# A change to a kernel

A Trainium2 kernel in Tile. Each change is traced through the code before it is run; then its result is given, and at the end why.

## The inputs

From the reference program:

~~~python
D_MODEL = 1024
BATCH = 1
SEQ = 1024
DEPTH = 1
GRID_W = 64
CTX_LEN = 256
EPS = 1e-6
RET_HEADS = 4
RET_QK_DIM = 128
RET_V_DIM = 256
RET_QK_WIDTH = RET_HEADS * RET_QK_DIM
RET_V_WIDTH = RET_HEADS * RET_V_DIM
RET_CHUNK = 128
ROPE_BASE = 10000.0
HY_WIDTH = 512
HY_SHORT = 3
HY_POS_DIM = 33
HY_BANDS = (HY_POS_DIM - 1) // 2
HY_FFN = 64
HY_DECAY_TARGET = 1e-2
HY_FAST_PCT = 0.3
HY_SLOW_PCT = 1.5
N_GROUPS = 4
EXPERTS_PER_GROUP = 8
N_EXPERTS = N_GROUPS * EXPERTS_PER_GROUP
TOP_K = 2
EXPERT_HIDDEN = 512
MOE_BLOCK = 128
IN_WIDTH = 2 * RET_QK_WIDTH + 2 * RET_V_WIDTH + 3 * HY_WIDTH + 2 * D_MODEL
IN_SPLITS = (RET_QK_WIDTH, 2 * RET_QK_WIDTH, 2 * RET_QK_WIDTH + RET_V_WIDTH, 2 * RET_QK_WIDTH + 2 * RET_V_WIDTH, 2 * RET_QK_WIDTH + 2 * RET_V_WIDTH + 3 * HY_WIDTH, 2 * RET_QK_WIDTH + 2 * RET_V_WIDTH + 3 * HY_WIDTH + D_MODEL)
MLA_HEADS = 8
QK_NOPE = 64
QK_ROPE = 32
V_DIM = 64
Q_LORA = 384
KV_LORA = 256
Q_BLOCK = 128
MLA_OUT = MLA_HEADS * V_DIM
def setup_inputs(seed=0):
    out = dict(first_inputs(seed))
    for name, value in second_inputs(seed + 1).items():
        if name != "x":
            out[name + "_2"] = value
    return out
def setup_inputs(seed=0):
    import zlib
    import numpy as np
    out = dict(_drawn_inputs(seed))
    spreads = {}
    factors = {'hy_conv_b': 4.084,
     'hy_ffn_b1': 6.079,
     'hy_ffn_freq': 5.954,
     'hy_ffn_b2': 4.314,
     'router_group_b': 4.868,
     'router_expert_b': 4.748,
     'q_norm_g_2': 8.0,
     'kv_norm_g_2': 4.656,
     'k_k_2': 39.064,
     'k_a_2': 3.049,
     'lnx_g_2': 20.345,
     'lnx_b_2': 44.181,
     'gate_b_2': 6.03,
     'router_group_b_2': 12.191,
     'router_expert_b_2': 16.449,
     'norm_final_g_2': 7.869,
     'norm_ffn_g_2': 5.235}
    for name, (base, spread) in spreads.items():
        noise = np.random.default_rng([zlib.crc32(name.encode()), seed]).standard_normal(out[name].shape)
        drawn = base * np.exp(spread * noise) if base else spread * noise
        out[name] = jnp.asarray(drawn.astype(out[name].dtype))
    for name, factor in factors.items():
        out[name] = (out[name] * factor).astype(out[name].dtype)
    return out
~~~

## The kernel

This version passes the check below. Parts that the changes do not touch are left out, as marked.

~~~python
import math
from contextlib import ExitStack
import numpy as np
import concourse.bass as bass
import concourse.tile as tile
from concourse import mybir
from concourse.masks import make_identity
F32 = mybir.dt.float32
F32R = mybir.dt.float32r
BF = mybir.dt.bfloat16
I32 = mybir.dt.int32
U32 = mybir.dt.uint32
AF = mybir.ActivationFunctionType
OP = mybir.AluOpType
PSUM = bass.MemoryType.PSUM
DRAM = bass.MemoryType.DRAM
P = 128
S = 1024
D = 1024
# ... lines 20 to 23 left out
def dram(t, offset, ap):
    return bass.AP(tensor=t.tensor, offset=t.offset + offset, ap=ap)
class Kern:
    def __init__(self, ctx, tc, I, out, dbg=None):
        self.ctx, self.tc, self.nc, self.I, self.out, self.dbg = ctx, tc, tc.nc, I, out, dbg or {}
        nc = self.nc
        self.const = ctx.enter_context(tc.tile_pool(name="const", bufs=1))
        self.dr = ctx.enter_context(tc.tile_pool(name="dr", bufs=1, space=DRAM))
        self.ident = self.const.tile([P, P], F32, name="ident")
        make_identity(nc, self.ident)
# ... lines 34 to 37 left out
    def split(self, src, hi, lo, lo_eng=None, hi_eng=None):
        nc = self.nc
        if hi_eng is None:
            nc.scalar.activation(hi, src, AF.Copy)
# ... lines 42 to 49 left out
    def load_w(self, pool, parts, kt, raw_bufs=2, bufs=12, half=4, eng=None, tag="", lazy=False, width=512, rpool=None, gain=None):
# ... lines 51 to 62 left out
        def one(i, r):
            with self.tc.high_priority():
# ... lines 65 to 68 left out
                else:
                    nc.scalar.activation(h, r, AF.Copy, scale=gain[:, i:i + 1])
                    nc.vector.scalar_tensor_tensor(l, r, gain[:, i:i + 1], h.bitcast(F32), op0=OP.mult, op1=OP.subtract)
            return h, l
        if lazy:
            return (one(i, r) for i, r in enumerate(raws))
        hl = [one(i, r) for i, r in enumerate(raws)]
        return [x[0] for x in hl], [x[1] for x in hl]
    def columns(self, pool, psum, items, name, eng=None):
# ... lines 78 to 81 left out
        for key, ap in items:
# ... lines 83 to 86 left out
            flat = dram(ap, 0, [[P, rows], [1, P]])
# ... lines 88 to 92 left out
        nc.tensor.transpose(pt[:, :P], st, self.ident)
# ... lines 94 to 96 left out
    def rstd(self, out, ss, n, tmp, eps=EPS):
# ... lines 98 to 101 left out
        nc.vector.reciprocal(out, t)
# ... lines 103 to 106 left out
    def ada_vec(self, pool, psum):
        nc, I = self.nc, self.I
        st = pool.tile([16, P], F32, name="cst", bufs=1)
        nc.sync.dma_start(st[0:8], dram(I["c"], 0, [[P, 8], [1, P]]))
        nc.sync.dma_start(st[8:16], dram(I["c_ctx"], 0, [[P, 8], [1, P]]))
        pt = psum.tile([P, 512], F32, name="pc", tag="pt")
        nc.tensor.transpose(pt[:, :16], st, self.ident[:16, :16])
        self.silu_c = self.const.tile([P, 16], F32, name="silu_c")
        nc.scalar.activation(self.silu_c, pt[:, :16], AF.Silu)
    def ada_part(self, pool, psum, part, name, bufs=4):
# ... lines 117 to 119 left out
        bias = pool.tile([P, 512], F32, name="ada_bias", bufs=1)
        for r in range(4):
            nc.gpsimd.dma_start(bias[32 * r:32 * r + 2], dram(I["ada_b"], part * 2048 + r * 512, [[0, 2], [1, 512]]))
# ... lines 123 to 133 left out
        for r in range(4):
            nc.vector.tensor_tensor(a[32 * r:32 * r + 2], ps[32 * r:32 * r + 2], bias[32 * r:32 * r + 2], OP.add)
        return a
    def rows_T(self, pool, psum, row, ntile, A, B, hi, lo, name):
# ... lines 138 to 142 left out
        for m in range(ntile):
# ... lines 144 to 147 left out
            if m % g == g - 1:
# ... lines 149 to 152 left out
                for k in range(KT):
                    pt = psum.tile([P, 512], F32, name="ptr", tag="pt")
                    for i in range(g):
                        nc.tensor.transpose(pt[:, i * P:(i + 1) * P], xs[m0 + i][:, k * P:(k + 1) * P], self.ident)
                    sl = slice(m0 * P, (m + 1) * P)
                    t = pool.tile([P, 512], F32, name="tT", bufs=2)
                    nc.scalar.activation(t[:, :g * P], pt[:, :g * P], AF.Identity, scale=A[:, k:k + 1], bias=B[:, k:k + 1])
                    self.split(t[:, :g * P], hi[:, k, sl], lo[:, k, sl], hi_eng=nc.vector,
                               lo_eng=nc.gpsimd if k % 2 else None)
    def loaded_rows(self, pool, src, bufs=6, tag="xrow"):
# ... lines 163 to 167 left out
    def mix1_in(self, exz):
# ... lines 169 to 185 left out
        with tc.tile_pool(name="a1", bufs=2) as pool, tc.tile_pool(name="a1t", bufs=2, space=PSUM) as pst, \
# ... lines 187 to 193 left out
            def features(rp, order, one):
                for b0 in range(0, len(order), 4):
                    fs = order[b0:b0 + 4]
                    parts, i = [], 0
                    while i < 4:
                        n = 1
                        while i + n < 4 and fs[i + n] == fs[i] + n:
# ... lines 201 to 204 left out
                    for j, f in enumerate(fs):
                        js = slice(j * P, (j + 1) * P)
                        dst = one(f)
                        for t2 in range(2):
                            ps = psm.tile([P, 512], F32, name="ps")
                            sl = slice(t2 * 512, (t2 + 1) * 512)
# ... lines 211 to 214 left out
            def gate(f):
                bcol = col["g_b"][:, f:f + 1] if f < 8 else col["bT"][:, f - 8:f - 7]
                to = self.gT[f * P:(f + 1) * P] if f < 8 else self.gates[(f - 20) * P:(f - 19) * P]
                def put(ps, sl):
                    t = t512()
                    nc.scalar.activation(t, ps, AF.Silu if f < 8 else AF.Sigmoid, bias=bcol)
                    nc.gpsimd.dma_start(to[:, sl], t)
                return put
            with tc.tile_pool(name="a1r", bufs=2, side="right") as rp, tc.tile_pool(name="fl", bufs=1, side="right") as fp, \
                    tc.tile_pool(name="flm", bufs=2, space=PSUM) as psf:
                with tc.tile_pool(name="a1x", bufs=2) as xp:
# ... lines 226 to 233 left out
                    for j in range(4):
                        nc.tensor.transpose(pt[:, j * P:(j + 1) * P], a0[:, j * P:(j + 1) * P], self.ident)
# ... lines 236 to 247 left out
            with tc.tile_pool(name="a1v", bufs=2) as rp:
# ... lines 249 to 263 left out
                with tc.tile_pool(name="a1h", bufs=2) as hp:
                    x1f, vf = range(12, 16), range(16, 20)
                    x1 = [None]
                    def hy(f):
# ... lines 268 to 271 left out
                        def put(ps, sl):
                            nc.scalar.activation(ut[:, 1 + sl.start:1 + sl.stop], ps, AF.Identity,
                                                 bias=col["bT"][:, c:c + 1])
# ... lines 275 to 287 left out
                            if f in vf:
# ... lines 289 to 291 left out
                                for par in range(2):
                                    pt = pst.tile([P, 512], F32, name="ptz", tag="pt")
                                    for st in range(4):
                                        nc.tensor.transpose(pt[:, st * P:(st + 1) * P],
                                                            acc[:, 256 * st + par:256 * (st + 1):2], self.ident)
# ... lines 297 to 308 left out
    def qkv(self, wp, rp, qp, pst, psm, AB, hh, hl, t512):
# ... lines 310 to 312 left out
        for blk in (2, 3, 0, 1):
# ... lines 314 to 324 left out
            nc.gpsimd.dma_start(bb, dram(b_in, blk * 512, [[0, P], [1, 512]]))
            for m in range(NT + (2 if blk else 0)):
# ... lines 327 to 341 left out
                cosb = rope[:, m, 0, None, :].to_broadcast([P, 4, P])
# ... lines 343 to 347 left out
                for s_ in range(2):
                    for a_ in range(2):
                        nc.gpsimd.tensor_tensor(uv[:, :, a_, s_], tv[:, :, a_, 1 - s_],
                                                sn[:, a_, None, s_].to_broadcast([P, 4, 32]), OP.mult)
# ... lines 352 to 355 left out
                for hd in range(4):
                    nc.tensor.transpose(pt[:, hd * P:(hd + 1) * P], r[:, hd * P:(hd + 1) * P], self.ident)
                rT = t512()
                nc.scalar.activation(rT, pt, AF.Copy)
# ... lines 360 to 379 left out
    def filters(self, outer, psm):
        nc, tc, I = self.nc, self.tc, self.I
        filt = outer.tile([P, 8, 1024], F32, name="filt", bufs=1)
        with tc.tile_pool(name="fg", bufs=2, side="right") as pool:
            one = lambda shape, name: pool.tile(shape, F32, name=name, bufs=1)
            w1, w2, w3 = one([33, 64], "fw1"), one([64, 64], "fw2"), one([64, 1024], "fw3")
            cols = one([64, 8], "fcols")
            feats = one([33, S], "feats")
            nc.gpsimd.dma_start(feats, I["k_feats"])
            nc.gpsimd.dma_start(w1, I["hy_ffn_w1"][0])
            for i, n in enumerate(("hy_ffn_freq", "hy_ffn_b1", "hy_ffn_b2")):
                nc.gpsimd.dma_start(cols[:, i:i + 1], dram(I[n], 0, [[1, 64], [1, 1]]))
            nc.gpsimd.dma_start(w2, I["hy_ffn_w2"][0])
            nc.gpsimd.dma_start(w3, I["hy_ffn_w3"][0])
            tcol, delta = one([P, 8], "tcol"), one([P, 512], "delta")
            nc.gpsimd.dma_start(tcol, I["k_tcol"])
            nc.gpsimd.dma_start(delta, dram(I["k_delta"], 0, [[0, P], [1, 512]]))
            for i in (1, 2):
                nc.vector.tensor_tensor(cols[:, 2 + i:3 + i], cols[:, i:i + 1], cols[:, 0:1], OP.mult)
            hid = [one([64, S], f"hid{i}") for i in range(2)]
            for i in range(2):
                for t2 in range(2):
                    sl = slice(t2 * 512, (t2 + 1) * 512)
# ... lines 403 to 405 left out
            ones = one([P, P], "ones")
            nc.gpsimd.memset(ones, 1.0)
            l1 = [psm.tile([P, 512], F32, name="l1") for d in range(2)]
            for i in range(8):
                dec = pool.tile([P, 512], F32, name="dec")
                nc.scalar.activation(dec, delta, AF.Exp, scale=tcol[:, i:i + 1])
# ... lines 412 to 419 left out
            inv = one([P, 1024], "inv")
            for d in range(2):
                nc.vector.reciprocal(inv[:, d * 512:(d + 1) * 512], l1[d])
# ... lines 423 to 425 left out
    def filters_f(self, filt, psm):
        nc, tc, I = self.nc, self.tc, self.I
        self.Hf = self.scratch("Hf", [4, 512, 512])
        with tc.tile_pool(name="ff", bufs=2, side="right") as pool:
            one = lambda shape, name: pool.tile(shape, F32, name=name, bufs=1)
            for c in range(2):
                E = one([P, 4, 512], "Eev")
                for par in range(2):
# ... lines 434 to 446 left out
                    for f in range(4):
                        if par == 0:
                            nc.scalar.activation(E[:, f], acc[f], AF.Copy, scale=1.0 / 1024)
# ... lines 450 to 455 left out
    def hyena(self, zp, zh, zl, raws, exz, exm):
# ... lines 457 to 460 left out
        with tc.tile_pool(name="hyd", bufs=1) as pool, tc.tile_pool(name="hyp", bufs=1) as pp, tc.tile_pool(name="hym", bufs=8, space=PSUM) as psm:
# ... lines 462 to 473 left out
            with tc.tile_pool(name="hye", bufs=1) as ep:
                T = lambda: ep.tile([P, 512], F32, name="hyt512", bufs=7)
                for fg in ((0, 1), (2,), (3,)):
# ... lines 477 to 486 left out
                    for f in fg:
# ... lines 488 to 493 left out
                        for c in range(2):
                            e = T()
                            nc.scalar.activation(e, EO[f][c], AF.Copy)
# ... lines 497 to 536 left out
            for c in range(4):
                nc.scalar.activation(y1[:, c], ps1[c], AF.Copy)
# ... lines 539 to 555 left out
    def log_sigmoid(self, pool, out, x, n):
        nc = self.nc
        T = lambda nm: pool.tile([P, n], F32, name=nm, bufs=1)
        y, d, s2, p = T("ls_y"), T("ls_d"), T("ls_s2"), T("ls_p")
        nc.scalar.activation(y, x, AF.Abs)
        nc.scalar.activation(y, y, AF.Exp, scale=-1.0)
        nc.vector.tensor_scalar(d, y, 2.0, None, op0=OP.add)
        nc.vector.reciprocal(d, d)
# ... lines 564 to 572 left out
    def decays(self, cp, tp):
        nc, I = self.nc, self.I
        ks = 128.0 ** -0.5
        T = lambda shape, name, dt=F32: tp.tile(shape, dt, name=name)
        dl, lg = T([P, 8], "dl"), T([P, 8], "lg")
        nc.gpsimd.dma_start(dl, dram(I["ret_decay_logit"], 0, [[0, P], [1, 8]]))
# ... lines 579 to 599 left out
        nc.scalar.activation(gc, lg, AF.Exp, scale=128.0)
        Dm = cp.tile([P, 4, P], F32, name="Dm")
        dq = cp.tile([P, 8, P], F32, name="dq")
        for h in range(4):
            nc.vector.tensor_scalar(Dm[:, h], dpos, lg[:, h:h + 1], None, op0=OP.mult)
            nc.vector.scalar_tensor_tensor(Dm[:, h], dneg, lg[:, 4 + h:5 + h], Dm[:, h], op0=OP.mult, op1=OP.add)
            nc.scalar.activation(dq[:, h], rowf, AF.Exp, scale=lg[:, h:h + 1])
            nc.scalar.activation(dq[:, 4 + h], rowb, AF.Exp, scale=lg[:, 4 + h:5 + h])
# ... lines 608 to 610 left out
    def retention(self, pst):
# ... lines 612 to 614 left out
        with tc.tile_pool(name="rtc", bufs=1, side="right") as cp:
            with tc.tile_pool(name="rts", bufs=1, side="right") as tp:
                dk, gc, dq, Dm = self.decays(cp, tp)
            with tc.tile_pool(name="rt", bufs=1, side="right") as pool, \
                    tc.tile_pool(name="rtm", bufs=1, space=PSUM) as psm:
                for h in range(4):
# ... lines 621 to 631 left out
                    def decayed(d, k):
                        kd = pool.tile([P, 4, P], F32, name="kd", bufs=2)[:, :k.shape[1]]
                        nc.scalar.activation(kd, k, AF.Copy, scale=dk[:, 4 * d + h:4 * d + h + 1])
# ... lines 635 to 659 left out
                    for c0 in range(0, NC, 4):
                        qd = pool.tile([P, 2, 4, P], F32, name="qd")
                        for d in range(2):
                            nc.gpsimd.tensor_tensor(qd[:, d], qT[:, c0 * P:(c0 + 4) * P].rearrange("p (c i) -> p c i", c=4),
                                                    dq[:, 4 * d + h, None, :].to_broadcast([P, 4, P]), OP.mult)
# ... lines 665 to 669 left out
                        nc.vector.tensor_tensor(A, pa, Dm[:, h, None, :].to_broadcast([P, 4, P]), OP.mult)
# ... lines 671 to 681 left out
                    for t2 in range(2):
                        cs, sl = slice(4 * t2, 4 * t2 + 4), slice(t2 * 512, (t2 + 1) * 512)
                        nc.gpsimd.tensor_tensor(o[:, cs], o[:, cs], ss[:, 1, cs, None].to_broadcast([P, 4, 256]), OP.mult)
                        for v in range(2):
# ... lines 686 to 689 left out
                            for c in range(4):
                                nc.tensor.transpose(pt[:, c * P:(c + 1) * P], o[:, 4 * t2 + c, v * P:(v + 1) * P], self.ident)
                            nc.vector.tensor_tensor(g, g, pt, OP.mult)
                            nc.gpsimd.dma_start(self.rgT[f * P:(f + 1) * P, sl], g)
    def merge(self, wp, rpool, psm, gates, projs, mixed, tanh=False, order=(0, 1), bufs=12, late=False):
        nc = self.nc
        for b0 in range(0, KT, 4):
            ws = []
            def acts(k0, H, L, src, t2):
                if b0 == 0 and src is not None:
                    sl = slice(t2 * 512, (t2 + 1) * 512)
# ... lines 701 to 721 left out
            for t2 in range(2):
                sl = slice(t2 * 512, (t2 + 1) * 512)
# ... lines 724 to 739 left out
    def mix1(self, exp):
        nc, tc, I = self.nc, self.tc, self.I
        wr = self.wr
        with tc.tile_pool(name="mx", bufs=1, side="right") as mp:
            mixed = mp.tile([P, KT, S], F32, name="mixed")
            with tc.tile_pool(name="mw", bufs=2) as wp, tc.tile_pool(name="mwm", bufs=8, space=PSUM) as psm, \
                    tc.tile_pool(name="mg", bufs=1) as gp, tc.tile_pool(name="mh", bufs=1) as hp:
                hl = [[p.tile([P, kt, S], F32R, name=nm + x) for x in "hl"] for p, nm, kt in ((gp, "rg", 8), (hp, "hy", 4))]
# ... lines 748 to 805 left out
    def scales1(self, pool):
        nc, I = self.nc, self.I
        def row(dst, src):
            nc.gpsimd.dma_start(dst, dram(src, 0, [[0, P], [1, D]]))
            return dst
        one = lambda name: pool.tile([P, D], F32, name=name, bufs=1)
        gt1, sh2 = (row(one(n), self.ada[0, 2 * i:]) for i, n in enumerate(("gt1", "sh2")))
        sc2, self.gt2 = (row(t, self.ada[1, 2 * i:]) for i, t in enumerate((pool.tile([P, D], F32, name="t"), self.const.tile([P, D], F32, name="gt2"))))
        g2 = row(one("g2"), I["norm2_g"])
        nc.vector.scalar_tensor_tensor(g2, sc2, 1.0, g2, op0=OP.add, op1=OP.mult)
        return gt1, g2, sh2
    def scales2(self, pool):
        g2 = pool.tile([P, D], F32, name="g2", bufs=1)
        self.nc.gpsimd.dma_start(g2, dram(self.I["norm_ffn_g_2"], 0, [[0, P], [1, D]]))
        return None, g2, None
    def router_weights(self, pool, sfx):
# ... lines 822 to 824 left out
        for c0, n, nm in ((0, 4, "group"), (4, 32, "expert")):
            nc.gpsimd.dma_start(rw[:, :, c0:c0 + n], I[f"router_{nm}_w{sfx}"][0].rearrange("(k p) n -> p k n", p=P))
            nc.gpsimd.dma_start(rb[:, c0:c0 + n], dram(I[f"router_{nm}_b{sfx}"], 0, [[0, P], [1, n]]))
        return rw, rb
    def logits(self, pool, pst, psm, x, rw):
        nc = self.nc
        xT = pool.tile([P, KT, P], F32, name="uT")
        for h in range(2):
            pt = pst.tile([P, 512], F32, name="pt")
            for k in range(4):
                nc.tensor.transpose(pt[:, k * P:(k + 1) * P], x[:, (4 * h + k) * P:(4 * h + k + 1) * P], self.ident)
            nc.scalar.activation(xT[:, 4 * h:4 * h + 4], pt.rearrange("p (k t) -> p k t", k=4), AF.Copy)
# ... lines 837 to 840 left out
    def router(self, pool, pst, psm, g2, sh2, sfx):
# ... lines 842 to 846 left out
        for k in range(KT):
            nc.tensor.transpose(pc[:, k:k + 1], g2[0:1, k * P:(k + 1) * P], self.ident[0:1, 0:1])
        gc = pool.tile([P, KT], F32, name="gc", bufs=1)
        nc.vector.tensor_copy(gc, pc[:, :KT])
        nc.vector.tensor_tensor(rw, rw, gc[:, :, None].to_broadcast([P, KT, 36]), OP.mult)
# ... lines 852 to 864 left out
    def first_zero(self, pool, hot, d, iota64, n, nm):
        nc = self.nc
        c = pool.tile([P, NT, n], F32, name=nm + "_c", bufs=1)
        i = pool.tile([P, NT], F32, name=nm + "_i", bufs=1)
        at = iota64[:, None, :n].to_broadcast([P, NT, n])
        nc.vector.scalar_tensor_tensor(c, d, 0.0, at, op0=OP.is_equal, op1=OP.mult)
        nc.vector.tensor_reduce(i, c, axis=mybir.AxisListType.X, op=OP.min)
        nc.vector.tensor_tensor(hot, at, i[:, :, None].to_broadcast([P, NT, n]), OP.is_equal)
    def below(self, pool, d, x, n, nm):
        mx = pool.tile([P, NT], F32, name=nm + "_m", bufs=1)
        self.nc.vector.tensor_reduce(mx, x, axis=mybir.AxisListType.X, op=OP.max)
        self.nc.vector.tensor_tensor(d, x, mx[:, :, None].to_broadcast([P, NT, n]), OP.subtract)
    def softmax(self, pool, out, d, n, nm):
        nc = self.nc
        z = pool.tile([P, NT], F32, name=nm + "_z", bufs=1)
        nc.scalar.activation(out, d, AF.Exp)
        nc.vector.tensor_reduce(z, out, axis=mybir.AxisListType.X, op=OP.add)
        nc.vector.reciprocal(z, z)
        nc.vector.tensor_tensor(out, out, z[:, :, None].to_broadcast([P, NT, n]), OP.mult)
# ... lines 884 to 910 left out
    def route(self, pool, psm, sfx, first, twin):
        nc = self.nc
        AX = mybir.AxisListType.X
        T = lambda s, k, dt=F32: pool.tile(s, dt, name="r_" + k, bufs=1)
# ... lines 915 to 923 left out
        nc.vector.tensor_tensor(se, L[:, :, 4:36].rearrange("p m (g e) -> p m g e", g=4),
                                gh[:, :, :, None].to_broadcast([P, NT, 4, 8]), OP.mult)
# ... lines 926 to 929 left out
        for k in range(2):
            self.first_zero(pool, eh[:, k], d[k], iota64, 8, "r_ef")
            nc.vector.tensor_tensor(hot[:, k], gh[:, :, :, None].to_broadcast([P, NT, 4, 8]),
                                    eh[:, k, :, None, :].to_broadcast([P, NT, 4, 8]), OP.mult)
# ... lines 934 to 948 left out
        nc.vector.tensor_tensor(cmp, tot[:, :32, None].to_broadcast([P, 32, 7]),
                                over[:, None].to_broadcast([P, 32, 7]), OP.is_gt)
# ... lines 951 to 980 left out
        wide = lambda x: x[:, None].to_broadcast([P, NT, 32])
# ... lines 982 to 986 left out
        def picked(name, per, scale, op, by):
            big, x, out = T([P, 2, NT, 32], "big"), T([P, 2, NT], name), T([P, 2, NT], name + "i", I32)
            nc.vector.tensor_tensor(big, hv, per[:, None].to_broadcast([P, 2, NT, 32]), OP.mult)
            nc.vector.tensor_reduce(x, big, axis=AX, op=OP.add)
            nc.vector.tensor_scalar(out, x, scale, None, op0=OP.mult)
# ... lines 992 to 997 left out
        for k in range(2):
            ks = slice(k * NT, (k + 1) * NT)
            nc.vector.tensor_tensor(sh[:, ks], iota[:, None].to_broadcast([P, NT, P]),
                                    slot[:, ks, None].to_broadcast([P, NT, P]), OP.is_equal)
            nc.vector.tensor_tensor(h48[:, ks], iota[:, None, :NB].to_broadcast([P, NT, NB]),
                                    blk[:, ks, None].to_broadcast([P, NT, NB]), OP.is_equal)
            nc.vector.tensor_tensor(bt[:, k, :, 0], h48[:, ks], m8[:, :, None].to_broadcast([P, NT, NB]), OP.mult)
# ... lines 1005 to 1012 left out
        nc.scalar.activation(fr[:, 1], ps[:, NB:2 * NB], AF.Copy)
# ... lines 1014 to 1018 left out
        if twin:
            nc.vector.scalar_tensor_tensor(oi[:, 0], place, part, num, op0=OP.is_equal, op1=OP.mult)
            nc.vector.tensor_reduce(col[:, 0:1], oi[:, 0], axis=AX, op=OP.add)
            nc.tensor.transpose(pc[0:1, 0:P], col[:, 0:1], self.ident)
# ... lines 1023 to 1026 left out
        nc.tensor.transpose(pc[0:1, P:2 * P], col[:, 1:2], self.ident)
# ... lines 1028 to 1034 left out
        nc.vector.tensor_tensor(te, eh, ep[:, None].to_broadcast([P, 2, NT, 8]), OP.mult)
        nc.vector.tensor_reduce(top, te, axis=AX, op=OP.add)
        nc.vector.tensor_tensor(den, top[:, 0], top[:, 1], OP.add)
        nc.vector.reciprocal(den, den)
        nc.vector.tensor_tensor(den, den, pst, OP.mult)
        nc.vector.tensor_tensor(wgt, top, den[:, None].to_broadcast([P, 2, NT]), OP.mult)
        w3, bw = T([P, 3, 2, NT], "w3", BF), T([P, 2, NT, 3, NB], "bt", BF)
        for j in range(3):
# ... lines 1043 to 1045 left out
            for k in range(2):
                nc.vector.tensor_tensor(bw[:, k, :, j], h48[:, k * NT:(k + 1) * NT],
                                        w3[:, j, k, :, None].to_broadcast([P, NT, NB]), OP.mult)
# ... lines 1049 to 1053 left out
    def expert_rows(self, pool, pst, ids):
# ... lines 1055 to 1059 left out
        for h in range(2):
            pt = pst.tile([P, 512], F32, name="pt")
            for k in range(4):
                nc.tensor.transpose(pt[:, k * P:(k + 1) * P], xg[:, (4 * h + k) * P:(4 * h + k + 1) * P], self.ident)
# ... lines 1064 to 1066 left out
    def expert(self, pool, wpool, pst, psm, blocks, dst, H, w13, w2, gt, engs=(None,) * 3, end=False):
        nc = self.nc
        hk = H // P
        def hidden(hp):
# ... lines 1071 to 1075 left out
            for k in range(hk):
                nc.tensor.transpose(pt[:, k * P:(k + 1) * P], s[:, k * P:(k + 1) * P], self.ident)
# ... lines 1078 to 1097 left out
        for (sh, sl), (_, ids, wgt) in zip(hid, blocks):
            y = pool.tile([P, D], F32, name="y", bufs=3)
            for b in range(2):
                bs = slice(b * 512, (b + 1) * 512)
                py = psm.tile([P, 512], F32, name="py", bufs=2)
# ... lines 1103 to 1108 left out
                nc.scalar.activation(y[:, bs], py, AF.Copy, scale=wgt)
# ... lines 1110 to 1143 left out
    def moe(self, sfx, H, gt, dst, first, twins, wside, rside):
# ... lines 1145 to 1147 left out
        with tc.tile_pool(name="mw" + sfx, bufs=1, side=wside) as wpool:
# ... lines 1149 to 1151 left out
            with tc.tile_pool(name="me" + sfx, bufs=2) as pool, tc.tile_pool(name="met" + sfx, bufs=2, space=PSUM) as pst, \
# ... lines 1153 to 1160 left out
                one = list(range(first)) + list(range(first + len(twins), 32))
                turns = []
                for t in range(32):
                    j = twins.index(t) if t in twins else None
                    turns.append([one.pop(0)] if j is None else [first + j, 32 + j])
# ... lines 1166 to 1191 left out
    def gain_row(self, pool, name):
        g = pool.tile([P, D], F32, name="gain", bufs=1)
        self.nc.gpsimd.dma_start(g, dram(self.I[name], 0, [[0, P], [1, D]]))
        return g
    def mix2(self, exm, exp):
        nc, tc, I = self.nc, self.tc, self.I
        wr = exm.enter_context(tc.tile_pool(name="wr2", bufs=2, side="right"))
        with tc.tile_pool(name="nx", bufs=1) as mp:
            mixed = mp.tile([P, KT, S], F32, name="mixed")
            with tc.tile_pool(name="nr", bufs=1, side="right") as rp, tc.tile_pool(name="nw", bufs=2, side="right") as wp, \
                    tc.tile_pool(name="ng", bufs=1) as gp, tc.tile_pool(name="nwm", bufs=6, space=PSUM) as psm:
                (rh, rl), (oh, ol) = [[p.tile([P, 4, S], F32R, name=nm + x) for x in "hl"] for nm, p in (("r", rp), ("o", gp))]
                self.merge(wp, wr, psm, self.gates2, [(I["w_br_rwkv_2"][0], 4, rh, rl, self.rwT),
                                                      (I["w_br_mla_2"][0], 4, oh, ol, self.oT)],
# ... lines 1206 to 1229 left out
    def rows2(self, pool, psum, hi, lo):
        nc = self.nc
        g = self.gt2
        nc.sync.dma_start(g, dram(self.I["final_norm_g"], 0, [[0, P], [1, D]]))
        for m in range(NT):
# ... lines 1235 to 1247 left out
            nc.vector.tensor_scalar(dg, self.ident, ss[:, 3:4], None, op0=OP.mult)
# ... lines 1249 to 1255 left out
    def mix2_in(self, ex, exm):
# ... lines 1257 to 1264 left out
        with tc.tile_pool(name="c1", bufs=2) as pool:
            hh = pool.tile([P, KT, S], F32R, name="hh", bufs=1)
            hl = pool.tile([P, KT, S], F32R, name="hl", bufs=1)
            with tc.tile_pool(name="c1t", bufs=2, space=PSUM) as pst, tc.tile_pool(name="c1m", bufs=4, space=PSUM) as psm:
                col = self.col2
                with tc.tile_pool(name="c1w", bufs=2) as wp:
# ... lines 1271 to 1275 left out
                    with tc.tile_pool(name="c1q", bufs=2) as qp:
                        rope = qp.tile([P, NT, 2, 32], F32, name="rope2", bufs=1)
                        nc.gpsimd.dma_start(rope, I["k_rope2"].rearrange("(m p) a d -> p m a d", p=P))
                        def rot(dst, src, m, nh, w):
                            d_, s_ = dst[:, :, w - 32:], src
                            tmp = qp.tile([P, 8, 32], F32, name="rtmp")[:, :nh]
                            nc.vector.tensor_tensor(tmp[:, :, 0:16], s_[:, :, 16:32],
                                                    rope[:, m, None, 1, 0:16].to_broadcast([P, nh, 16]), OP.mult)
                            nc.vector.tensor_tensor(tmp[:, :, 16:32], s_[:, :, 0:16],
                                                    rope[:, m, None, 1, 16:32].to_broadcast([P, nh, 16]), OP.mult)
                            nc.vector.tensor_tensor(d_, s_, rope[:, m, None, 0].to_broadcast([P, nh, 32]), OP.mult)
# ... lines 1287 to 1290 left out
                        for blk in range(2):
# ... lines 1292 to 1298 left out
                            for m in range(NT):
# ... lines 1300 to 1310 left out
                                if m % 4 == 3:
# ... lines 1312 to 1316 left out
                                    for k in range(n):
                                        pt = pst.tile([P, 512], F32, name="ptz", tag="pt")
                                        for i in range(4):
                                            nc.tensor.transpose(pt[:, i * P:(i + 1) * P], zz[m - 3 + i][:, k * P:(k + 1) * P],
                                                                self.ident)
                                        t = t512()
                                        nc.scalar.activation(t, pt, AF.Copy, scale=gain[:, k:k + 1])
                                        self.split(t, H[:, k, ts], L[:, k, ts])
                        wuq = [self.load_w(wp, [I["w_uq_2"][0][:, b * 384:(b + 1) * 384]], 3, bufs=10, half=2) for b in range(2)]
                        for m in range(NT):
                            sl = slice(m * P, (m + 1) * P)
                            q = qp.tile([P, 8, 96], F32, name="qk")
                            for b in range(2):
# ... lines 1330 to 1334 left out
                                nc.scalar.activation(qb[:, :, :64], pv[:, :, :64], AF.Copy)
# ... lines 1336 to 1338 left out
                        for m in range(NT):
# ... lines 1340 to 1342 left out
                            for b in range(2):
# ... lines 1344 to 1347 left out
                                nc.scalar.activation(kk[:, 4 * b:4 * b + 4, :64], pv[:, :, :64], AF.Copy)
                                nc.scalar.activation(vv[:, 4 * b:4 * b + 4], pv[:, :, 64:], AF.Copy)
                            nc.vector.tensor_copy(kk[:, :, 64:], krope[:, m, None].to_broadcast([P, 8, 32]))
# ... lines 1351 to 1366 left out
    def feat_in(self, wp, psm, hh, hl, fs, width=4):
        nc, tc, I, col = self.nc, self.tc, self.I, self.col2
        w_in = I["w_in_2"][0]
        with ExitStack() as ex:
# ... lines 1371 to 1380 left out
            while i0 < len(fs):
                n = 1
                while n < width and i0 + n < len(fs) and fs[i0 + n] == fs[i0] + n:
# ... lines 1384 to 1387 left out
                for j in range(n):
# ... lines 1389 to 1394 left out
                    for t2 in range(2):
                        ps = psm.tile([P, 512], F32, name="ps")
                        sl = slice(t2 * 512, (t2 + 1) * 512)
                        for k in range(KT):
                            self.mm3(ps, wh[k][:, js], wl[k][:, js], hh[:, k, sl], hl[:, k, sl], k == 0, k == KT - 1)
                        if rk:
                            nc.scalar.activation(zt[:, 1 + t2 * 512:1 + (t2 + 1) * 512], ps, AF.Copy)
                        else:
                            t = fp.tile([P, 512], F32, name="t512", bufs=3)
                            nc.scalar.activation(t, ps, AF.Tanh, scale=0.5, bias=gb[:, f - 15:f - 14])
                            nc.gpsimd.dma_start(self.gates2[(f - 15) * P:(f - 14) * P, sl], t)
                    if rk:
                        o = t1k()[:, :S]
                        nc.vector.tensor_scalar(o, zt[:, 1:S + 1], mid[:, f:f + 1], None, op0=OP.mult)
                        nc.vector.scalar_tensor_tensor(o, zt[:, 0:S], col["mu_prev"][:, f:f + 1], o, op0=OP.mult, op1=OP.add)
                        nc.vector.scalar_tensor_tensor(o, zt[:, 2:S + 2], col["mu_next"][:, f:f + 1], o, op0=OP.mult, op1=OP.add)
                        dst = self.rkk[f // 4, f % 4 * P:(f % 4 + 1) * P] if f < 8 else self.zs[f * P:(f + 1) * P]
                        nc.gpsimd.dma_start(dst, o)
                i0 += n
    def mla_values(self, pool):
        nc = self.nc
        self.oT = self.scratch("oT", [512, S])
        self.psum2 = self.scratch("psum2", [8, 2, 2, 512])
        V = pool.tile([P, NT, 8, 129], F32R, name="V", bufs=1)
        one = pool.tile([P, NT, 8], F32, name="vone", bufs=1)
        nc.vector.memset(one, 1.0)
        nc.vector.tensor_copy(V[:, :, :, 64], one)
        for m in range(0, NT, 2):
            v = pool.tile([P, 1024], F32, name="v", bufs=2).rearrange("p (m c) -> p m c", m=2)
            nc.sync.dma_start(v, self.vN2[m * P:(m + 2) * P].rearrange("(m p) c -> p m c", p=P))
            v = v.rearrange("p m (h d) -> p m h d", h=8)
            self.split(v, V[:, m:m + 2, :, 0:64], V[:, m:m + 2, :, 65:129])
        return V
    def mla_head(self, pool, pst, h, out):
        nc = self.nc
        src, hs = {}, slice(h * 96, (h + 1) * 96)
# ... lines 1431 to 1442 stand in the diff
                pt = pst.tile([P, 512], F32, name="pt")
                for i in range(4):
                    nc.tensor.transpose(pt[:96, i * P:(i + 1) * P], src[nm][:, 4 * t2 + i], self.ident)
                sl = slice(t2 * 512, (t2 + 1) * 512)
                self.split(pt[:96], out[nm][0][:96, sl], out[nm][1][:, sl])
                yield
        mx = pool.tile([P, 3, NT], F32, name="mx")
        for m in range(NT):
            for b in range(2):
                ps = pst.tile([P, 512], F32, name="pt")
                nc.tensor.matmul(ps, lhsT=out["q"][0][:96, m * P:(m + 1) * P], rhs=out["k"][0][:96, b * 512:(b + 1) * 512],
                                 start=True, stop=True)
                nc.vector.tensor_reduce(mx[:, b, m:m + 1], ps, axis=mybir.AxisListType.X, op=OP.max)
            yield
        nc.vector.tensor_tensor(mx[:, 2], mx[:, 0], mx[:, 1], OP.max)
        for t2 in range(2):
            pt = pst.tile([P, 512], F32, name="pt")
            for i in range(4):
                nc.tensor.matmul(pt[96:97, i * P:(i + 1) * P], lhsT=mx[:, 2, 4 * t2 + i:4 * t2 + i + 1], rhs=self.ident,
                                 start=True, stop=True, tile_position=(0, 96))
            nc.scalar.activation(out["q"][0][96:97, t2 * 512:(t2 + 1) * 512], pt[96:97], AF.Copy, scale=-1.0)
            yield
# ... lines 1465 to 1471 stand in the diff
            (kh, kl), (qh, ql) = T["k"], T["q"]
            T = {}
            nx = self.mla_head(pool, pst, h + 1, T) if h < 7 else iter(())
            todo = []
            def av(t2, po, k, ph, pl):
                vh, vl = V[:, k, h, 0:65], V[:, k, h, 65:129]
                nc.tensor.matmul(po[:65], lhsT=vh, rhs=ph, start=(k == 0), stop=False)
# ... lines 1479 to 1496 stand in the diff
                for k in range(NT):
                    ks = slice(k * P, (k + 1) * P)
                    ps = pss.tile([P, 512], F32, name="ps")
                    nc.tensor.matmul(ps, lhsT=kh[:, ks], rhs=qh[:, sl], start=True, stop=False)
                    nc.tensor.matmul(ps, lhsT=kh[:96, ks], rhs=ql[:, sl], start=False, stop=False)
                    nc.tensor.matmul(ps, lhsT=kl[:, ks], rhs=qh[:96, sl], start=False, stop=True)
                    p = pool.tile([P, 512], F32, name="p", bufs=3)
                    nc.scalar.activation(p, ps, AF.Exp, scale=scale)
                    ph = pool.tile([P, 512], F32R, name="ph", bufs=3)
# ... lines 1506 to 1511 stand in the diff
            for a in todo:
# ... lines 1513 to 1518 stand in the diff
        self.vs = self.scratch("vs", [16, P, 4, 64])
        self.load_hsel(pool)
        ks = []
        for p in range(4):
            k = pool.tile([P, S], F32, name="kk", bufs=4)
            nc.sync.dma_start(k, self.rkk[1, p * P:(p + 1) * P])
            ks.append(k)
        for t2 in range(2):
            sl = slice(t2 * 512, (t2 + 1) * 512)
            pv = psm.tile([P, 512], F32, name="pk", tag="pt")
            for p in range(4):
                sq = pool.tile([P, 512], F32, name="sq")
                nc.scalar.activation(sq, ks[p][:, sl], AF.Square, scale=col["k_k"][:, p:p + 1])
                self.head_sums(pv, p, sq)
            nr = pool.tile([P, 512], F32, name="nr", bufs=1)
            nc.scalar.activation(nr, pv, AF.Sqrt)
            nc.vector.tensor_scalar(nr, nr, 1e-12, 2.0, op0=OP.max, op1=OP.mult)
            nc.vector.reciprocal(nr, nr)
            for p in range(4):
                ps = psm.tile([P, 512], F32, name="pk", tag="pt")
                self.head_spread(ps, p, nr)
                nc.vector.scalar_tensor_tensor(ks[p][:, sl], ks[p][:, sl], col["k_k"][:, p:p + 1], ps, op0=OP.mult,
                                               op1=OP.mult)
                nc.gpsimd.dma_start(self.rkk[2, p * P:(p + 1) * P, sl], ks[p][:, sl])
        for p in range(4):
            v = pool.tile([P, S + 128], F32, name="v")
            nc.gpsimd.memset(v[:, 0:64], 0.0)
            nc.gpsimd.memset(v[:, S + 64:], 0.0)
            nc.sync.dma_start(v[:, 64:S + 64], self.zs[1024 + p * P:1024 + (p + 1) * P])
            vt = pool.tile([P, 16, 64], F32, name="vt")
            for w0_ in range(0, 17, 4):
                nw = min(4, 17 - w0_)
                pt = psm.tile([P, 4, P], F32, name="pk", tag="pt")
                for i in range(nw):
                    nc.tensor.transpose(pt[:, i], v[:, (w0_ + i) * 64:(w0_ + i) * 64 + P], self.ident)
                ne = min(nw, 16 - w0_)
                if ne > 0:
                    nc.scalar.activation(vt[64:, w0_:w0_ + ne], pt[64:, :ne, 0:64], AF.Copy)
# ... lines 1557 to 1559 left out
    def rwkv_prep(self, pool, psm, psg):
# ... lines 1561 to 1574 left out
        one = lambda shape, name: pool.tile(shape, F32, name=name, bufs=1)
        tri, gm = one([P, 2, P], "tri"), one([P, 2, P], "gm")
        nc.gpsimd.dma_start(tri, I["k_tri"])
        nc.gpsimd.dma_start(gm, I["k_gmask"])
        half = one([P, 12], "half")
        nc.vector.tensor_scalar(half[:, 0:8], col["a0"], 0.5, None, op0=OP.mult)
        nc.vector.tensor_scalar(half[:, 8:12], col["k_a"], 0.5, None, op0=OP.mult)
        aup, ad = one([P, 512], "aup"), one([P, S], "ad")
        nc.sync.dma_start(aup, I["a_up_2"][0].rearrange("d r c -> (d r) c"))
        nc.sync.dma_start(ad, self.zs[1664:1792])
        for d in range(2):
# ... lines 1586 to 1592 left out
            for p, q in [(p, 2 * half + i) for half in (range(2) if d == 0 else (1, 0)) for p in range(4) for i in range(2)]:
# ... lines 1594 to 1603 left out
                T = lambda nm, n=2: pool.tile([P, Q], F32, name=nm, bufs=n)
# ... lines 1605 to 1609 left out
                nc.scalar.activation(a, ps[:, :Q], AF.Tanh, scale=0.5, bias=half[:, 4 * d + p:4 * d + p + 1])
# ... lines 1611 to 1615 left out
                nc.scalar.activation(sig, ps[:, :Q].rearrange("p (i c) -> p i c", i=2), AF.Tanh, scale=0.5)
# ... lines 1617 to 1628 left out
                nc.scalar.activation(en, pc[:, :Q], AF.Exp, scale=-1.0)
# ... lines 1630 to 1650 left out
                for x in range(2):
                    nc.vector.tensor_tensor(G[x], pg[x], gm[:, d, None, :].to_broadcast([P, NC, P]), OP.mult)
# ... lines 1653 to 1657 left out
                nc.sync.dma_start(dram(self.lm[d], m0 * 4096, [[64, P], [8 * 4096, NC], [1, 64]]), G[0][:, :, 0:64])
                bs = pool.tile([P, NC, P], F32, name="bs")
                nc.gpsimd.tensor_tensor(bs, ab[:, :, 128:256], self.dcs[:, d, cq, p:p + 1].to_broadcast([P, NC, P]),
                                        OP.mult)
                pt = psg.tile([P, NC, P], F32, name="pg")
                for c in range(NC):
                    nc.tensor.transpose(pt[:, c], bs[:, c], self.ident)
                bk = pool.tile([P, NC, P], F32, name="bkn")
                nc.scalar.activation(bk, pt, AF.Copy)
# ... lines 1667 to 1688 left out
    def rwkv_inverse2(self, pool, psum, d, tags, groups):
# ... lines 1690 to 1692 left out
        for g in groups:
# ... lines 1694 to 1696 left out
            nc.sync.dma_start(Z, dram(self.zm[d], g * 16 * 8192, [[64, P], [8192, 16], [1, 64]]))
            for h in range(2):
                nc.sync.dma_start(ZT[64 * h + b1:64 * h + b1 + 32],
                                    dram(self.zt[d], (g * 32 + h) * 1024, [[32, 32], [2048, 16], [1, 32]]))
            r1, r2 = [[slice(64 * h + b, 64 * h + b + 32) for h in range(2)] for b in (b1, b2)]
            c2 = slice(b2, b2 + 32)
            for lhs, l, rhs, r, rows, out, where in ((Z, c2, ZT, slice(0, 32), r1, r2, A),
# ... lines 1704 to 1709 left out
                nc.scalar.activation(where[out[0]], ps[out[0]], AF.Copy)
# ... lines 1711 to 1713 left out
    def rwkv_scan(self, pool, psc):
        nc, tc, I = self.nc, self.tc, self.I
        self.yd = [self.scratch(f"yd{i}", [512, S]) for i in range(2)]
        T8 = lambda nm, n=2: pool.tile([P, 2, 4, 64], F32, name=nm, bufs=n)
        PS = lambda nm: psc.tile([P, 2, 4, 64], F32, name=nm, tag="pa", bufs=1)
# ... lines 1719 to 1723 left out
        for i in range(16):
# ... lines 1725 to 1742 left out
            for d, c in enumerate(cs):
                for h in range(2):
                    nc.gpsimd.tensor_tensor(Wd[hs[h], d], W[hs[h], d, :, h],
                                            self.dcs[hs[h], d, c, :, None].to_broadcast([64, 4, 64]), OP.mult)
# ... lines 1747 to 1752 left out
            py = psc.tile([P, 2, 4, 64], F32, name="py", bufs=1)
# ... lines 1754 to 1760 left out
            nc.scalar.activation(W[hs[0], :, :, 0], pu[hs[0]], AF.Copy)
# ... lines 1762 to 1772 left out
            nc.scalar.activation(y, py, AF.Copy)
# ... lines 1774 to 1777 left out
    def mixers2(self, ex):
        tc = self.tc
        ps = lambda c, nm, n, **kw: c.enter_context(tc.tile_pool(name=nm, bufs=n, space=PSUM, **kw))
# ... lines 1781 to 1799 left out
    def rwkv_pre(self, pool, psm):
# ... lines 1801 to 1808 left out
        nc.scalar.activation(gd, gd, AF.Tanh, scale=0.5)
        nc.vector.tensor_scalar(gd, gd, 0.5, 0.5, op0=OP.mult, op1=OP.add)
        pre = {}
        for t2 in range(2):
            for p in range(4):
                sl, pr = slice(t2 * 512, (t2 + 1) * 512), slice(p * P, (p + 1) * P)
# ... lines 1815 to 1826 left out
                nc.scalar.activation(g, ps, AF.Copy)
                pre[t2, p] = bo, g
        return pre
    def rwkv_out(self, pool, psm, pre):
# ... lines 1831 to 1833 left out
        for t2 in range(2):
            sl = slice(t2 * 512, (t2 + 1) * 512)
# ... lines 1836 to 1852 left out
            for p in range(4):
                pr = slice(p * P, (p + 1) * P)
                y, (bo, g) = yc[p], pre[t2, p]
# ... lines 1856 to 1858 left out
                nc.scalar.activation(y, y, AF.Identity, scale=col["lnx_g"][:, p:p + 1], bias=col["lnx_b"][:, p:p + 1])
# ... lines 1860 to 1935 left out
~~~

## The check

Each version is built for the chip and then run in the instruction-level simulator with its race detector on. The run must end, and the outputs must be finite and agree with the reference within bounds. A version can fail by a data race, a semaphore race, a deadlock, NaN or inf, wrong values, a read of memory that it has not written, or a refusal by the build. The simulator fills memory that was never written with NaN and refuses most reads of bytes that still belong to an earlier tile. Tile gives a tile its slot at its first write; tiles of one tag take their slots in the order in which the code first writes them, while other ready work may be reordered; a deadlock over slots is found when the kernel is built. The race detector takes semaphore waits and drains, with what follows from them, as order. Queue order serves between TensorE's matmuls and transposes, except in the row-tile case below; on another engine it does not order a compute instruction's write after an earlier compute instruction's read, whatever the distance. It also counts as data races, when nothing orders them, two engines on one PSUM bank and 32-partition quadrant, reads included; two matmuls from different row tiles of one tiling mode into one bank and quadrant; and two Pool instructions in which different Q7 cores both read or both write the same 16 partitions, the cores being counted from each operand's start partition. A wait on an engine's compute instruction covers its earlier compute instructions. Most reads of SBUF or PSUM bytes last written under another tensor's name are refused, padding included.

## Change 1, to the kernel above

~~~diff
--- before.py
+++ after.py
@@ -1431,12 +1431,12 @@
         for nm, dsrc in (("k", self.KN), ("q", self.qN)):
             src[nm] = pool.tile([P, NT, 96], F32, name="src" + nm)
             nc.sync.dma_start(src[nm], dsrc[:, hs].rearrange("(m p) d -> p m d", p=P))
-            out[nm] = pool.tile([97, S], F32R, name=nm + "h"), pool.tile([96, S], F32R, name=nm + "l")
-        one = pool.tile([P, S], F32, name="one", bufs=1)
-        if h == 0:
-            nc.gpsimd.memset(one[96:97], 1.0)
-            self.one = one
-        nc.scalar.activation(out["k"][0][96:97], self.one[96:97], AF.Copy)
+            if h < 2:
+                self.heads[h][nm] = [pool.tile([96 + x, S], F32R, name=f"{nm}{x}{h}", bufs=1) for x in (1, 0)]
+            out[nm] = self.heads[h % 2][nm]
+        if h < 2:
+            nc.scalar.activation(out["k"][0][96:97].rearrange("p (a b) -> p a b", a=8),
+                                 self.ident[96:97, None, :].to_broadcast([1, 8, P]), AF.Identity, scale=0.0, bias=1.0)
         yield
         for nm in "kq":
             for t2 in range(2):
@@ -1465,7 +1465,7 @@
     def mla(self, pool, V, pss, pst, pso):
         nc = self.nc
         scale = 96.0 ** -0.5
-        T = {}
+        T, self.later, self.heads = {}, [], ({}, {})
         for _ in self.mla_head(pool, pst, 0, T):
             pass
         for h in range(8):
@@ -1479,18 +1479,21 @@
                 nc.tensor.matmul(po[:64], lhsT=vl, rhs=ph, start=False, stop=False)
                 nc.tensor.matmul(po[:65], lhsT=vh, rhs=pl, start=False, stop=(k == NT - 1))
                 if k == NT - 1:
-                    o = pool.tile([65, 512], F32, name="o")
+                    o = pool.tile([65, 512], F32, name="o", bufs=3)
                     nc.scalar.activation(o, po[:65], AF.Copy)
                     z = self.psum2[h, t2]
                     nc.sync.dma_start(z[0:1], o[64:65])
                     r = pool.tile([P, 2, 4], F32, name="zr")
                     nc.sync.dma_start(r[:, 0], z[0].rearrange("(p m) -> p m", p=P))
-                    nc.vector.reciprocal(r[:, 1], r[:, 0])
-                    nc.sync.dma_start(z[1].rearrange("(p m) -> p m", p=P), r[:, 1])
                     zb = pool.tile([64, 512], F32, name="zb")
-                    nc.sync.dma_start(zb, dram(z[1], 0, [[0, 64], [1, 512]]))
-                    nc.gpsimd.tensor_tensor(o[:64], o[:64], zb, OP.mult)
-                    nc.gpsimd.dma_start(self.oT[h * 64:(h + 1) * 64, t2 * 512:(t2 + 1) * 512], o[:64])
+                    def inverse():
+                        nc.vector.reciprocal(r[:, 1], r[:, 0])
+                        nc.sync.dma_start(z[1].rearrange("(p m) -> p m", p=P), r[:, 1])
+                        nc.sync.dma_start(zb, dram(z[1], 0, [[0, 64], [1, 512]]))
+                    def scaled():
+                        nc.gpsimd.tensor_tensor(o[:64], o[:64], zb, OP.mult)
+                        nc.gpsimd.dma_start(self.oT[h * 64:(h + 1) * 64, t2 * 512:(t2 + 1) * 512], o[:64])
+                    self.later += [[4, inverse], [8, scaled]]
             for t2 in range(2):
                 po = pso.tile([P, 512], F32, name="po")
                 sl = slice(t2 * 512, (t2 + 1) * 512)
@@ -1506,6 +1509,10 @@
                     pl = pool.tile([P, 512], F32R, name="pl", bufs=3)
                     self.split(p, ph, pl)
                     next(nx, None)
+                    for x in self.later:
+                        x[0] -= 1
+                    while self.later and self.later[0][0] <= 0:
+                        self.later.pop(0)[1]()
                     todo.append((t2, po, k, ph, pl))
                     if len(todo) > 1:
                         av(*todo.pop(0))
@@ -1513,6 +1520,9 @@
                 av(*a)
             for _ in nx:
                 pass
+            if h == 7:
+                for x in self.later:
+                    x[1]()
             yield
     def rwkv_keys(self, pool, psm):
         nc, col = self.nc, self.col2
~~~

### Trace

1. The diff, hunk by hunk.
   - `mla_head`: the per-call `kh/kl/qh/ql` tiles become eight tiles with `bufs=1`, kept in `self.heads[h % 2]`. The tile `one` goes. Row 96 of kh is written only for h < 2, from `self.ident[96:97]`.
   - `mla` start: adds `self.later` and `self.heads`.
   - `av`: `o` gets `bufs=3`. The reciprocal, the DRAM round trip and the final multiply with its store to `self.oT` move into the closures `inverse` and `scaled`, with counts 4 and 8.
   - The k loop: decrements the counts and pops ready entries before `todo.append`.
   - The head's end: for h == 7 the remaining closures run.

2. Persistent heads, names and shapes. `f"{nm}{x}{h}"` gives k10, k00, q10, q00, k11, k01, q11 and q01, with 97 rows for x=1 and 96 rows for x=0. Tuple position 0 is the 97-row hi tile, as `out["q"][0][96:97]` needs. Each tile is 4 KiB per partition, so the set is 32 KiB. The removed `one` gave back 4 KiB, and a third `o` costs 2 KiB. The pool's own `bufs` is on a left-out line, but the pool does not grow if it was two.

3. Row 96 of kh. Could it be stale or lost for h ≥ 2? The split writes `out[nm][0][:96, sl]`, rows 0 to 95 only, so row 96 keeps the value written at h = 0 or 1. That value is Identity(0.0 * ident + 1.0). The Trainium skill gives ACTIVATE as func(scale * in + bias) (ScalarE: Activation LUTs), and ident holds finite 0 and 1, so the result is 1.0. The input has shape [1, 8, 128], the output has shape [1, 8, 128], and both start at partition 96. Row 96 of qh is rewritten for every head by the transposing matmul's copy. The row is sound.

4. Reuse of a head's tiles. During head h the generator `nx` fills `heads[(h+1) % 2]`, while the scores read `heads[h % 2]`. At h = 1, `nx` writes the h = 2 data into slot 0, last read by head 0's matmuls, all of which precede it in program order. The write after read falls on tracked tile accesses, and semaphores are generated for them. `for _ in nx: pass` finishes filling before h advances. No data is replaced before its readers.

5. When do the closures run? `todo` holds one entry, so `av` for t2=0, k=7 of head h is called at t2=1, k=0, after that trip's decrement. It appends [4, inverse] and [8, scaled], called A.
   - At t2=1, k=1, 2, 3, 4 the first count goes 3, 2, 1, 0, so A's inverse runs at k=4.
   - A's scaled goes 7 at k=1 and reaches 1 at k=7. It is not run in this head.
   - `for a in todo` calls `av` for t2=1, k=7 and appends B's pair.
   - In the next head, t2=0, k=0: A's scaled reaches 0 and runs. B's inverse reaches 3.
   - B's inverse runs at k=3 and B's scaled at k=7, both with the next head current.

6. Tile lifetimes under that timing. Does an `o` lose its slot before its scaled? At B's `av`, A's `o` is still pending, so two are live. At the next head's A, B's scaled ran one trip before (t2=0, k=7), so one other at most is live. Three slots suffice. For `zb`, the first write is in `inverse`: A's at k=4, read at the next k=0, and B's first write at k=3 after that. The intervals do not overlap, so even one slot serves. For `zr`, A's read at k=4 precedes B's write at the head's end. No slot cycle appears here.

7. What values do the closures see? Each `av` call has its own `o`, `r`, `z`, `zb`, and `t2` is a parameter of `av`, so these are fixed per call. `z = self.psum2[h, t2]` is evaluated at once, with the right head. `scaled` however names `h` in `self.oT[h * 64:(h + 1) * 64, ...]`. Neither `av` nor `scaled` binds h: it is the loop variable of `for h in range(8)` in `mla`, and Python reads it when the closure is called.

8. Running that by hand with step 5.
   - Head 0, t2=0: scaled is called with h = 1, so it stores to rows 64:128, columns 0:512.
   - Head 0, t2=1: called at h = 1, k=7 of t2=0, so rows 64:128, columns 512:1024.
   - Head 1, both halves: called at h = 2, so rows 128:192.
   - Head 6, both halves: called at h = 7, so rows 448:512.
   - Head 7: the closing `if h == 7` runs the rest at h = 7, rows 448:512, overwriting head 6's data. The two stores to the same rows are on tracked DRAM tile accesses.
   
   No call ever has h = 0 in `scaled`: the first fires in head 1. Rows 0:64 of `self.oT` are therefore never written. The removed inline store wrote them at h = 0. Rows 64:448 hold the previous head's output.

9. Who reads rows 0:64? `self.oT = self.scratch("oT", [512, S])` is a new scratch, and no other printed line writes it. `mix2` passes `(I["w_br_mla_2"][0], 4, oh, ol, self.oT)` to `merge`. With kt = 4 that is all 512 rows, so block 0 includes rows 0:64. The load line itself is left out, but four tiles of 128 rows leave no way round them. This read is of DRAM never written, which the simulator fills with NaN.

10. Remaining places. On the last head the leftovers after h = 7 are A's scaled, B's inverse and B's scaled, in list order, so `zb` is written before its read. The scaled multiply is on GpSimd with both operands in SBUF, which is legal. PSUM use is unchanged.

11. Weighing. The late reading of h is certain on every schedule. It gives two effects: shifted head outputs, which alone would be wrong values, and 64 rows of `oT` never written. The second is met first, when `merge` loads `oT`. A NaN further on would be its consequence. The forecast is a read of never-written memory.

Verdict before the run: it reads memory that it has not written, or goes out of bounds (chance of passing: 3 in 100).

### Result

The version produced NaN or inf.

~~~text
NonfiniteError: oT_22663 has 32768 nan elements, 12.5%
~~~

## Trying a fix

Step 8 found this fault. The message's `oT_22663` is `self.oT`: 32768 is 64 rows by 512 columns, and 12.5% makes the loaded view 512 by 512, likely one `t2` half in `merge`. A repair can fix `h` in `scaled` when `av` defines it.

~~~diff
--- before.py
+++ after.py
@@ -1491,5 +1491,5 @@
                         nc.sync.dma_start(z[1].rearrange("(p m) -> p m", p=P), r[:, 1])
                         nc.sync.dma_start(zb, dram(z[1], 0, [[0, 64], [1, 512]]))
-                    def scaled():
+                    def scaled(h=h):
                         nc.gpsimd.tensor_tensor(o[:64], o[:64], zb, OP.mult)
                         nc.gpsimd.dma_start(self.oT[h * 64:(h + 1) * 64, t2 * 512:(t2 + 1) * 512], o[:64])
~~~

The default is evaluated at the `def`, inside `av`, and each head drains `todo` before `h` advances. All eight heads then store to their own 64 rows, in both halves, so `oT` is complete. No tile or count of instructions changes, nor the order in which the code writes them; the store addresses do. What remains is a fault the NaN hid, such as wrong values from row 96 or a race reported later; steps 3, 4 and 6 argue against those. Chance of passing: 90 in 100.

The patched version passed the check.

The patch cures the fault and adds no order. It gives up nothing: the delayed closures, the persistent head tiles and the three `o` slots all stay. The run confirms complete `oT` values in the simulator; the patched version was not run on a chip. It tests no hunk alone, so none is proven separately. The half-column load named in the cause was a guess at left-out lines of `merge`.

## Why change 1 failed

Python reads a closure's free variable when the closure is called, while a default argument is evaluated at the `def`. The rule is Python scoping, not the chip's. Before the change the store stood inline in `av`, which runs within its own head. On a chip (not run), rows 0:64 would hold whatever the DRAM held and rows 64:448 the preceding head's output.

The trace in hindsight. The forecast was right about the cause but not about the kind of failure: it named a read of unwritten memory, and the run reported NaN. Step 7 decided it by asking when `h` is read, and the row ranges of step 8 recount correctly. Step 11 is false where it places the NaN further on, as a consequence of such a read: the message names `oT` itself. Step 9 had already said that such DRAM is filled with NaN. Both steps rested on a load line that is left out. The patched version keeps the persistent head tiles and the three `o` slots and passed, which settles the doubts of steps 2 to 6 for this check; it was not run on a chip.

To carry over. When inline code moves into a closure that runs later, check for each outer variable it names whether it can be rebound before the call; where the value at creation is the one wanted, bind it there. Run the first trip by hand to see which rows lose their writer.
